# A change to a kernel

A Trainium2 kernel in raw Bass. Each change is traced through the code before it is run; then its result is given, and at the end why.

## The inputs

From the reference program:

~~~python
D_MODEL = 1024
BATCH = 1
SEQ = 512
DEPTH = 2
N_MIXERS = 2
PLE_DIM = 256
CONV_DIM = D_MODEL
CONV_WIDTH = 31
HEAD_DIM = 64
HEADS_PER_GROUP = 8
DILATION_GROUPS = ((128, 1), (512, 4), (2048, 16))
N_GROUPS = len(DILATION_GROUPS)
QKV_DIM = N_GROUPS * HEADS_PER_GROUP * HEAD_DIM
ATTN_OUT_DIM = HEADS_PER_GROUP * HEAD_DIM
BLOCK = 128
ROPE_THETA = 500000.0
ROT_DIM = HEAD_DIM // 4
EPS = 1e-6
NEG_INF = -1e30
N_CONV_LAYERS = (DEPTH + 1) // 2
N_ATTN_LAYERS = DEPTH // 2
OUT_SCALE = (2.0 * DEPTH) ** -0.5
PLE_SCALE = 0.5
DEPTH_2 = 1
CHUNK = 64
ATT_HEADS = 8
ATT_KV_HEADS = 2
ATT_HEAD_DIM = 64
IDX_HEADS = 8
IDX_HEAD_DIM = 64
TOPK_MAX = 256
Q_BLOCK = 128
MLSTM_HEADS = 4
MLSTM_QK_DIM = 64
MLSTM_V_DIM = 128
CONV_WIDTH_2 = 4
MIX_A = ATT_HEADS * ATT_HEAD_DIM
MIX_B = MLSTM_HEADS * MLSTM_V_DIM
D_FF = 2816
D_IN = sum(SPLIT_WIDTHS)
_drawn_inputs = setup_inputs
def setup_inputs(seed=0):
    out = dict(first_inputs(seed))
    for name, value in second_inputs(seed + 1).items():
        if name != "x":
            out[name + "_2"] = value
    return out
def setup_inputs(seed=0):
    import zlib
    import numpy as np
    out = dict(_drawn_inputs(seed))
    spreads = {}
    factors = {'norm_g': 7.191,
     'conv_dw_b': 5.406,
     'conv_ln_g': 8.0,
     'conv_ln_b': 8.0,
     'attn_q_norm': 8.0,
     'attn_k_norm': 8.0,
     'ple_norm_g': 33.731,
     'ffn1_norm_2': 5.276,
     'mix_norm_2': 3.849,
     'q_norm_2': 94.389,
     'k_norm_2': 92.637,
     'idx_k_norm_2': 112.232,
     'conv_b_2': 28.871,
     'b_i_2': 200.0,
     'b_f_2': 39.472,
     'm_head_norm_2': 64.0,
     'ffn2_norm_2': 23.702}
    for name, (base, spread) in spreads.items():
        noise = np.random.default_rng([zlib.crc32(name.encode()), seed]).standard_normal(out[name].shape)
        drawn = base * np.exp(spread * noise) if base else spread * noise
        out[name] = __import__('jax').numpy.asarray(drawn.astype(out[name].dtype))
    for name, factor in factors.items():
        out[name] = (out[name] * factor).astype(out[name].dtype)
    return out
~~~

## The kernel

This version passes the check below. Parts that the changes do not touch are left out, as marked.

~~~python
from collections import defaultdict
from contextlib import ExitStack, contextmanager
import numpy as np
import concourse.bass as bass
from concourse import mybir
P = 128
S = 512
D = 1024
KC = D // P
RING = 4
AHEAD = 3
EPS = 1e-6
# ... lines 13 to 17 left out
HEAD = 64
GROUPS = 3
TOPK = 128
MH = 4
NQ = S // P
# ... lines 23 to 61 left out
class Counts:
    def __init__(self):
        self.n, self.rate, self.i = defaultdict(int), {}, None
    def at(self, sem, off=0):
        v = self.n.get(sem, 0) + off
        if self.i is not None and self.rate.get(sem, 0):
            if v <= 0 and not isinstance(sem, str):
                raise ValueError(f"a wait in a loop against {v}: {sem.name}")
            return self.i * self.rate[sem] + v
        return v
    def up(self, sem, by=1):
        self.n[sem] = self.n.get(sem, 0) + by
        return self.at(sem)
    @contextmanager
    def repeat(self, eng, times, rates):
        before = dict(self.n)
# ... lines 78 to 80 left out
            yield i
        self.i = None
        made = {s: v - before.get(s, 0) for s, v in self.n.items() if v != before.get(s, 0)}
        if made != {s: r for s, r in rates.items() if r}:
            raise ValueError("rates: " + str({(s if isinstance(s, str) else s.name): r for s, r in made.items()}))
# ... lines 86 to 93 stand in the diff
PAIRS = UNITS // 2
IDX_TILE = 5
HEAD_SUMS = {2: ("c", 0), 3: ("c", 2), 4: ("h", 0), 5: ("c", 3), 6: ("c", 4), 7: ("h", 1), 8: ("c", 5),
             10: ("h", 2), 13: ("h", 3)}
MIX_TILES = (("v", 3), ("kv", 0), ("q", 0), ("o", 0), ("q", 1), ("q", 2), ("o", 1), ("q", 3), ("kv", 2), ("o", 2),
# ... lines 99 to 107 left out
SPARSE_UNITS = [(c, half, b) for b in range(NQ) for c in range(4) for half in range(2)]
BAND = [(HALF_BAND * b, min(HALF_BAND * b + HEAD, P)) for b in range(NQ)] + [(0, P)] * 2
BAND_AT = [HEAD * b for b in range(NQ)] + [NQ * HEAD, NQ * HEAD + P]
PT_COLUMNS = NQ * HEAD + 2 * P
WINDOW = 2 * P
QB = P // NQ
TIMES = {"chunk": 4 * len(QK_TILES), "unit": 4 * UNITS, "pair": 4 * PAIRS}
def build(nc, weights, x_in, ple_in, pos_in, params_in, consts_in, masks_in, out, spill):
    ctx = ExitStack()
    with ctx:
# ... lines 118 to 132 left out
        w_hi = sb("w_hi", [P, RING, D], F32R)
        w_lo = sb("w_lo", [P, RING, D])
        par = sb("par", [P, PARAM_ROW])
        con = sb("con", [P, NCONST])
        sq = sb("sq", [P, 2, S])
        tmp = sb("tmp", [P, 2, S])
# ... lines 139 to 141 left out
        rx = sb("rx", [P, S])
        ps = ctx.enter_context(nc.psum_tensor("ps", [P, 8, S], F32))
# ... lines 144 to 147 left out
        ident = const("ident")
        ones = const("ones")
        head_ones = const("head_ones")
        with ExitStack() as s_first:
# ... lines 152 to 162 left out
            _, _, _, rp = scope(("rp_Y", [P, KC, S], F32), ("rp_G", [P, KC, S], F32), ("rp_raw", [P, 4, S], F32),
# ... lines 164 to 171 left out
        with ExitStack() as s_mix:
# ... lines 173 to 179 left out
            with ExitStack() as s_ml:
                ml_U, ml_k, ml_m, ml_h, ml_EB, ml_cT = [s_ml.enter_context(nc.sbuf_tensor(n, sh, F32)) for n, sh in (
# ... lines 182 to 188 left out
        landed = [sem(f"landed{i}") for i in range(RING)]
# ... lines 190 to 195 left out
        lo_landed = [sem(f"lo_landed{i}") for i in range(RING)]
        tile_done = sem("tile_done")
        read_out = sem("read_out")
# ... lines 199 to 216 left out
        var_done = sem("var_done")
# ... lines 218 to 239 left out
        m_done = sem("m_done")
# ... lines 241 to 243 left out
        pt_done = sem("pt_done")
        o_done = sem("o_done")
        v_turned = sem("v_turned")
        v_copied = sem("v_copied")
# ... lines 248 to 269 left out
        def begin(k, stage):
            k.n[tile_done], k.n[read_out] = TILES0[stage], READ0[stage]
        def stage_end(eng, own, k, stage):
            for s, v in k.n.items():
                if stage == 9 and s in (s_done, m_done, e_done, p_done):
                    continue
                if v and s not in (tile_done, read_out, "prep", "tile") and s not in landed + lo_landed:
# ... lines 277 to 280 left out
            eng.drain().then_inc(ended[own], 1)
            k.up(ended[own])
            for other in ended:
                if other != own:
# ... lines 285 to 290 stand in the diff
            return ap.rearrange("p (l r) -> p r l", r=4)
        def residues(ap):
            return ap.rearrange("p (r l) -> p r l", r=4)
        def unit_rows(u):
            return slice(HEAD * (u % 2), HEAD * (u % 2) + HEAD), u // 2
        def by_block(ap):
            return ap.rearrange("p (m r l) -> p r m l", m=NQ, r=4)
# ... lines 298 to 304 stand in the diff
            if m < 2:
                return ds_kvi[:, m, :], ("k_norm2", "idx_norm")[m]
            return ds_U[:, m - 2, :], "q_norm2"
        def mix_out(s_):
# ... lines 309 to 314 left out
        def gate_a(n, width=None):
            t, n = (X, 4 + n) if n < 4 else (ga_late, n - 4)
            return t[:, n, :] if width is None else t[:, n:n + width, :]
# ... lines 318 to 331 left out
        V0 = GROUPS * 4
        def attention_over(k, chunk=(), unit=(), pair=()):
            for kind, sems in (("chunk", chunk), ("unit", unit), ("pair", pair)):
                for s in sems:
                    k.n[s] = k.n.get(s, 0) + TIMES[kind]
# ... lines 337 to 343 stand in the diff
            return t[:, bass.ds(j, 1), :]
        def flat(ap):
            return ap.rearrange("p a b -> p (a b)")
        def running_sums(c):
            return (cv_acc, tmp)[c % 2]
# ... lines 349 to 354 left out
        def _(sp):
            for q in (2, 3):
                sp.dma_start(X[:, 2 * q:2 * q + 2, :], x_in[:, 2 * q:2 * q + 2, :]).then_inc(x_loaded[q], 16)
            for u in range(RING):
                sp.dma_start(w_raw[:, u, :], weights[u]).then_inc(landed[u], 16)
            sp.wait_ge(lo_landed[1], 16)
# ... lines 361 to 364 left out
            with sp.Fori(1, n_tiles // RING) as i:
                for u in range(RING):
                    sp.wait_ge(lo_landed[u], 16 * i)
                    sp.dma_start(w_raw[:, u, :], weights[RING * i + u]).then_inc(landed[u], 16)
            for n in range(n_tiles // RING * RING, n_tiles + AHEAD):
                sp.wait_ge(lo_landed[n % RING], 16 * (n // RING))
                sp.dma_start(w_raw[:, n % RING, :], weights[n % N_TILES]).then_inc(landed[n % RING], 16)
# ... lines 372 to 376 left out
        def _(pool):
            def low(n):
                u = n % RING
                pool.wait_ge(hi_done, n + 1)
                pool.dma_start(w_lo[:, u, :], w_raw[:, u, :], accum_op=ALU.add).then_inc(lo_landed[u], 16)
# ... lines 382 to 409 left out
            for c in range(4):
                for j in range(SLOTS):
                    if j in QK_TILES:
# ... lines 413 to 418 left out
                        for h in range(2):
                            for to, of in ((0, 8), (8, 0)):
                                pool.dma_start(at_pair[h * HEAD + to:h * HEAD + to + 8, n % 2, :],
                                               raw[h * HEAD + of:h * HEAD + of + 8, :]).then_inc(pair_loaded[n % 2], 16)
# ... lines 423 to 426 left out
        def _(act):
# ... lines 428 to 432 left out
            def copy(out_ap, in_ap):
                return act.activation(out_ap, in_ap, ACT.Copy)
            def prep_hi():
# ... lines 436 to 438 left out
                if n >= RING:
                    act.wait_ge(tile_done, k.at("prep", 1 - RING))
                return copy(w_hi[:, s, :], w_raw[:, s, :])
            def prep_low():
                s = k.n.get("prep", 0) % RING
                act.activation(w_lo[:, s, :].bitcast(F32R), w_raw[:, s, :], ACT.Copy, scale=-1.0).then_inc(hi_done, 1)
                k.up("prep")
            def prep():
                prep_hi()
                prep_low()
            def prep_rates(tiles, **more):
                return {"prep": tiles, **{landed[s]: 4 * tiles for s in range(RING)}}
            def square(src):
# ... lines 452 to 454 left out
                act.activation(sq[:, n % 2, :], src, ACT.Square).then_inc(sq_done, 1)
# ... lines 456 to 467 left out
            def guess_var():
                act.wait_ge(var_done, k.up(var_done))
# ... lines 470 to 490 left out
            def split(dst, src_slot=None, src=None):
                act.wait_ge(tmp_done, k.up(tmp_done))
                copy(dst, tmp[:, src_slot, :] if src is None else src).then_inc(split_hi, 1)
                k.up(split_hi)
# ... lines 495 to 521 left out
            def ffn_up():
                logs()
                guess(4, 1.0 / D)
                with k.repeat(act, FF // 2, {scaled: 2, tmp_done: 2, gated: 2, split_hi: 2, **prep_rates(4)}) as i:
                    for j in range(2):
                        prep()
                        act.wait_ge(scaled, k.up(scaled))
                        act.activation(sq[:, j, :], sq[:, j, :], ACT.Silu).then_inc(gated, 1)
# ... lines 530 to 532 left out
                        copy(chunk(mid_hi, 2 * i + j), tmp[:, j:j + 1, :]).then_inc(split_hi, 1)
# ... lines 534 to 540 left out
            act.activation(sq[:, :, :], X[:, 4:6, :], ACT.Square).then_inc(first_squared, 1)
            act.wait_ge(x_loaded[3], 16)
            for j in range(2):
                act.activation(tmp[:, j, :], X[:, 6 + j, :], ACT.Square).then_inc(first_squared, 1)
# ... lines 545 to 556 left out
            copy(ex[:, 0:256].bitcast(F32R), col("taps", 0, 256)).then_inc(tap_hi, 1)
            act.wait_ge(tap_hi, 1)
            act.wait_ge(tap_low, 1)
            def conv_gate(c):
                act.wait_ge(tile_done, CONV_DONE["s", c])
# ... lines 562 to 571 left out
            for c in range(KC):
# ... lines 573 to 597 left out
                act.wait_ge(tile_done, CONV_DONE["g", c])
# ... lines 599 to 605 left out
            def projected(t):
                act.wait_ge(tile_done, k.up(tile_done))
                for q in range(2):
# ... lines 609 to 611 left out
                    copy(dst, src).then_inc(read_out, 1)
# ... lines 613 to 627 left out
            for c in range(KC + 1):
# ... lines 629 to 633 left out
                if c:
                    split(H_hi[:, c - 1, :], src=cv_Y[:, c - 1, :])
# ... lines 636 to 660 left out
            k.up(dve_out)
            normed = k.n[n_done]
            def exps(a, n):
                for u in pair_units(n):
                    act.wait_ge(m_done, UNITS * a + u + 1)
# ... lines 666 to 711 stand in the diff
                        act.wait_ge(tile_done, k.at(tile_done))
                        raw = at_raw[:, 6 * (c % 2) + QK_TILES.index(j), :]
# ... lines 714 to 725 stand in the diff
            begin(k, 5)
            act.dma_start(pl_P1[:, :, :], spill).then_inc(restored, 16)
            for m in range(4):
                new_x(2 * m, 2, G_hi, "ple_g1", read_out)
# ... lines 730 to 746 left out
            for c in range(KC):
                split(N_hi[:, c, :], c % 2)
# ... lines 749 to 751 left out
            k.up(tile_done, RAW_TILES)
            k.up(read_out, RAW_TILES)
            def exps(u):
                n = P * (SPARSE_UNITS[u][2] + 1)
                act.wait_ge(m_done, k.up(m_done))
                act.activation(ds_P[:, u % 2, 0:n], ds_P[:, u % 2, 0:n], ACT.Exp, bias=ds_st[:, u, 1:2],
                               accum_out=ds_st[:, u, 2:3]).then_inc(e_done, 1)
                k.up(e_done)
            for t in range(13):
                if t == 2:
                    act.wait_ge(small_turned, 1)
                    act.activation(IW[:, :, 0:8], ps[:, 4, :].rearrange("p (b r) -> p b r", r=P)[:, :, 0:8],
                                   ACT.Copy, scale=(HEAD ** -0.5) * (8 ** -0.5)).then_inc(small_copied, 1)
# ... lines 765 to 775 left out
                if t == 10:
                    act.wait_ge(small_turned, 2)
                    copy(ml_cT[:, :, 0:4], ps[:, 4, 0:16].rearrange("p (b h) -> p b h", h=4)).then_inc(small_copied, 1)
                if t == 12:
                    act.wait_ge(v_turned, V0 + 1)
                    copy(ml_U[:, 4, :], ps[:, 5, :]).then_inc(v_copied, 1)
# ... lines 782 to 791 left out
                if t >= RAW_TILES:
# ... lines 793 to 796 left out
                    act.wait_ge(tile_done, k.up(tile_done))
                    copy(first_out(t), ps[:, bank_of(TILES0[9] + t), :]).then_inc(read_out, 1)
                    k.up(read_out)
                if 0 <= t - 4 < MH:
# ... lines 801 to 803 left out
                    copy(ml_k[:, h, :], ps[HEAD:P, 7, :]).then_inc(qk_copied, 1)
# ... lines 805 to 812 left out
            for s_ in range(15):
# ... lines 814 to 816 left out
                if s_ == 10:
                    act.wait_ge(v_turned, V0 + MH + 1)
                    copy(ds_kvi[:, 2, :], ps[:, 7, :]).then_inc(v_copied, 1)
                if s_ < 3:
                    act.wait_ge(v_turned, V0 + s_ + 2)
                    copy(ml_U[:, 5 + s_, :], ps[:, 5 if s_ == 0 else 7, :]).then_inc(v_copied, 1)
# ... lines 823 to 848 left out
                if s_ < len(MIX_TILES):
                    act.wait_ge(tile_done, k.up(tile_done))
                    gate = MIX_TILES[s_][0] == "o"
# ... lines 852 to 923 left out
        def _(dve):
# ... lines 925 to 929 left out
            def prep():
                k.up("prep")
            def prep_rates(tiles):
                return {"prep": tiles}
# ... lines 934 to 976 left out
            def split(dst, src, hi):
                dve.wait_ge(split_hi, k.up(split_hi))
                dve.tensor_tensor(dst, src, hi.bitcast(F32), ALU.subtract).then_inc(split_lo, 1)
                k.up(split_lo)
# ... lines 981 to 1001 left out
                    dve.tensor_tensor(tmp[:, v, :], ps[:, bank_of(k.n["prep"] - AHEAD - 1), :], rx[:, :], ALU.mult)\
# ... lines 1003 to 1040 left out
                        dve.tensor_tensor(sq[:, j, :], ps[:, bank_of(k.n["prep"] - AHEAD - 1), :], rx[:, :],
                                          ALU.mult).then_inc(scaled, 1)
# ... lines 1043 to 1045 left out
                        dve.tensor_tensor(tmp[:, j, :], ps[:, bank_of(k.n["prep"] - AHEAD - 1), :], rx[:, :],
                                          ALU.mult).then_inc(read_out, 1)
# ... lines 1048 to 1077 left out
            def add_diag(c):
                if c < KC - 1:
                    dve.wait_ge(diag_out, c + 1)
                else:
                    dve.wait_ge(tile_done, CONV_DONE["d", c])
# ... lines 1083 to 1174 left out
            def gate(a):
                dve.wait_ge(o_done, UNITS * (a + 1))
                dve.wait_ge(gated, silus + a + 1)
                dve.tensor_tensor(by_residue(tmp[:, 0, :]), residues(ps[:, 6, :]), residues(at_SG[:, a % 2, :]),
                                  ALU.mult)\
                    .then_inc(tmp_done, 1)
                k.up(tmp_done)
                split(at_Yl[:, a, :], tmp[:, 0, :], at_Yh[:, a, :])
            def masked_pair(a, n):
                if a == 0 and n == 0:
                    dve.wait_ge(mask_loaded, 16)
                dve.wait_ge(s_done, PAIRS * a + n + 1)
                for u in pair_units(n):
                    st = at_st[:, u % 4, :]
                    link(dve.tensor_tensor_reduce(
                        out=unit_home(a, u), in0=ps[:, score_bank(a, u), :], in1=at_mask[:, unit_rows(u)[1], :],
                        scale=HEAD ** -0.5, scalar=TAKEN, op0=ALU.add, op1=ALU.max, accum_out=st[:, 0:1]))
                    dve.tensor_scalar(st[:, 1:2], st[:, 0:1], -1.0, None, ALU.mult).then_inc(m_done, 1)
            def normal_pair(a, n):
                for u in pair_units(n):
                    st, probs = at_st[:, u % 4, :], unit_home(a, u)
                    dve.wait_ge(e_done, UNITS * a + u + 1)
                    link(dve.reciprocal(st[:, 3:4], st[:, 2:3]))
                    dve.tensor_scalar(probs, probs, st[:, 3:4], None, ALU.mult).then_inc(p_done, 1)
            silus = k.n[gated]
            k.up(gated, 4)
# ... lines 1201 to 1237 stand in the diff
                        dve.wait_ge(pair_loaded[n % 2], 64 * (3 * c + n // 2 + 1))
                        dve.tensor_tensor(pair, pair, odd, ALU.mult)
                        link(dve.tensor_tensor(raw, raw, even, ALU.mult))
# ... lines 1241 to 1250 stand in the diff
            stage_end(dve, "dve", k, 4)
            begin(k, 5)
            link(dve.memset(var[:, :], 0.0))
            for m in range(4):
# ... lines 1255 to 1257 left out
                dve.wait_ge(tile_done, k.up(tile_done))
# ... lines 1259 to 1276 left out
            def first_raw(t):
                dve.wait_ge(tile_done, TILES0[9] + t + 1)
                dve.tensor_tensor(first_out(t), ps[:, bank_of(TILES0[9] + t), :], rx[:, :], ALU.mult)\
# ... lines 1280 to 1310 left out
            def masked(u):
# ... lines 1312 to 1320 left out
                dve.tensor_scalar(ds_st[:, u, 1:2], ds_st[:, u, 0:1], -1.0, None, ALU.mult).then_inc(m_done, 1)
# ... lines 1322 to 1377 left out
            for s_ in range(15):
                h, phase = divmod(s_, 3)
                if s_ - 1 in HEAD_SUMS:
                    dve.wait_ge(sq_used, k.up(sq_used))
                    dve.tensor_scalar(var[:, :], ps[:, 7, :], 1.0 / (P if HEAD_SUMS[s_ - 1][0] == "h" else HEAD), EPS,
                                      ALU.mult, ALU.add).then_inc(var_done, 1)
                    dve.wait_ge(var_done, k.up(var_done))
# ... lines 1385 to 1431 left out
            def gate(u):
                m = FILL[u][1]
                dve.wait_ge(tile_done, TILES0[10] + FILL_NO[u] + 1)
                dve.wait_ge(gated, sigmoids + m + 1)
                dve.tensor_tensor(mb[:, 2 * m:2 * m + 2, :], mb[:, 2 * m:2 * m + 2, :], ps[:, 0:2, :], ALU.mult)\
                    .then_inc(read_out, 1)
# ... lines 1438 to 1490 left out
        def _(pe):
            k = Counts()
            k.up(x_summed)
            def tile(groups, arriving=None, room=None, between=None):
# ... lines 1495 to 1497 left out
                for bank, first, last, blocks in groups:
                    if room is not None and bank in room:
                        pe.wait_ge(read_out, room[bank])
                    for n, (b, x_hi, x_lo) in enumerate(blocks):
# ... lines 1502 to 1505 left out
                        wh = w_hi[:, s, b * P:(b + 1) * P]
                        wl = w_lo[:, s, b * P:(b + 1) * P].bitcast(F32R)
                        for q, (w, x) in enumerate(((wh, x_hi), (wh, x_lo), (wl, x_hi))):
                            mm = pe.matmul(ps[:, bank, :], w, x, start=first and n == 0 and q == 0,
# ... lines 1510 to 1512 left out
            def two_tiles(banks, hi, lo, arriving, order, first_done=None):
# ... lines 1514 to 1516 left out
                for which, b in order:
# ... lines 1518 to 1520 left out
                    wh = w_hi[:, slots[which], b * P:(b + 1) * P]
                    wl = w_lo[:, slots[which], b * P:(b + 1) * P].bitcast(F32R)
                    for q, (w, x) in enumerate(((wh, hi), (wh, lo), (wl, hi))):
                        mm = pe.matmul(ps[:, banks[which], :], w, x[:, b, :], start=b == 0 and q == 0,
# ... lines 1525 to 1529 left out
            def first_tiles(arriving, late):
# ... lines 1531 to 1533 left out
                for n in range(KC + late):
                    for s in range(2):
# ... lines 1536 to 1542 left out
                        if n >= late:
# ... lines 1544 to 1546 left out
                            mm = pe.matmul(ps[:, s, :], w_lo[:, s, b * P:(b + 1) * P].bitcast(F32R), H_hi[:, b, :],
# ... lines 1548 to 1563 left out
            def pair(hi, lo, arriving=None):
# ... lines 1565 to 1599 left out
            def up():
                for u in range(2):
                    pe.wait_ge(read_out, k.at(read_out, -1))
                    tile([(bank_of(k.n["tile"]), True, True, blocks(H_hi, H_lo))], None if u else arrivals())
                    if u == 0:
                        norm()
                    tile([(bank_of(k.n["tile"]), True, True, blocks(H_hi, H_lo))])
                    k.up(read_out)
                with k.repeat(pe, FF // 2 - 1, {"tile": 4, read_out: 2, **{lo: 16 for lo in lo_landed}}):
                    for u in range(2):
                        pair(H_hi, H_lo)
                k.up(split_lo, FF)
# ... lines 1612 to 1629 left out
            for c in range(KC):
# ... lines 1631 to 1645 left out
                else:
                    pe.wait_ge(diag_made, c + 1)
                    for n, (yh, yl) in enumerate(shifted):
                        for q, (low, y) in enumerate(((0, yh), (0, yl), (1, yh))):
                            mm = pe.matmul(ps[:, 5, :], diag(c, low, n), y, start=n == 0 and q == 0,
                                           stop=n == NEAR_TAPS - 1 and q == 2)
                    mm.then_inc(diag_out, 1)
# ... lines 1653 to 1700 left out
            def near_scores(a, u, b):
                rows, r = unit_rows(u)
                q = 6 * (a % 2)
                out = ps[QB * b:QB * (b + 1), score_bank(a, u), 0:WINDOW].rearrange("p (j r l) -> p j r l", j=2, r=4)
                keys = residues(at_raw[rows, q + 1, :])
                queries = at_raw[rows, q, r * P + QB * b:r * P + QB * (b + 1)]
                if b > 0:
                    window = keys[:, :, QB * (b - 1):QB * (b + 1)].rearrange("p r (j l) -> p j r l", j=2)
                    return pe.matmul(out, queries, window, start=True, stop=True)
                return [pe.matmul(out[:, j], queries, keys[:, :, 0:QB], start=True, stop=True) for j in (1, 0)][-1]
            def far_scores(a, u, g, b):
                rows, r = unit_rows(u)
                q = 6 * (a % 2) + 2 * g
                at = WINDOW + (g - 1) * P
                return pe.matmul(ps[QB * b:QB * (b + 1), score_bank(a, u), at:at + P],
                                 at_raw[rows, q, r * P + QB * b:r * P + QB * (b + 1)],
                                 at_raw[rows, q + 1, r * P:(r + 1) * P], start=True, stop=True)
# ... lines 1718 to 1729 stand in the diff
                for g in (1, 2):
                    for b in (3, 2, 1, 0):
                        for u in pair_units(n):
                            mm = far_scores(a, u, g, b)
                mm.then_inc(s_done, 1)
            def two_values(a, first):
                if first == 0:
                    pe.wait_ge(v_copied, GROUPS * (a + 1))
                    if a:
                        pe.wait_ge(split_lo, gated_out + a)
                pe.wait_ge(pt_done, UNITS * a + first + 2)
                r = unit_rows(first)[1]
                for b in (4, 5, 0, 1, 2, 3):
                    for u in (first, first + 1):
                        rows = unit_rows(u)[0]
                        g, v = (0, b) if b < 4 else (b - 3, r)
# ... lines 1746 to 1752 stand in the diff
            def turn_probs(a, u):
                pe.wait_ge(p_done, UNITS * a + u + 1)
                probs = unit_home(a, u)
                for n, b in enumerate((1, 0, 2, 3)):
                    mm = pe.transpose(ps[:, turned_bank(u), n * P:(n + 1) * P], probs[:, b * P:(b + 1) * P], ident)
                mm.then_inc(t_done, 1)
            def turn_pair(a, n):
                if UNITS * a + 2 * n:
# ... lines 1761 to 1771 stand in the diff
                return mm
            for c in range(4):
                a = c - 1
                for j in range(SLOTS):
                    first = c == 0 and j == 0
                    pe.wait_ge(read_out, k.at(read_out, -1))
                    tile([(slot_bank(j), True, True, blocks(H_hi, H_lo))], arrivals() if first else None)
                    k.up(read_out)
                    if first:
                        pe.wait_ge(x_summed, k.at(x_summed))
# ... lines 1782 to 1840 stand in the diff
            squared(4)
            k.up(split_lo, KC)
            stage_end(pe, "pe", k, 5)
            begin(k, 6)
# ... lines 1845 to 1855 left out
            def turn_values(h, bank):
                pe.wait_ge(read_out, k.at(read_out, -1))
                if h:
                    pe.wait_ge(v_copied, V0 + h)
                for b in range(NQ):
                    mm = pe.transpose(ps[:, bank, b * P:(b + 1) * P], ml_U[:, 4 + h, b * P:(b + 1) * P], ident)
                mm.then_inc(v_turned, 1)
            def index_pairs(b):
                def pair(n):
# ... lines 1865 to 1872 left out
                    for h in (n - 1, n):
                        rows = slice(HEAD * (h % 2), HEAD * (h % 2) + HEAD)
# ... lines 1875 to 1879 left out
            for t in range(13):
# ... lines 1881 to 1892 left out
                if t == 2:
                    pe.wait_ge(read_out, k.at(read_out, -2))
                    for b in range(NQ):
                        mm = pe.transpose(ps[:, 4, b * P:(b + 1) * P], ml_sm[:, b * P:(b + 1) * P], ident)
                    mm.then_inc(small_turned, 1)
# ... lines 1898 to 1912 left out
                if t == 9:
                    pe.wait_ge(rs_done, k.at(rs_done))
                    pe.wait_ge(gates_done, 1)
                    for b in range(NQ):
                        mm = pe.transpose(ps[:, 4, 4 * b:4 * b + 4], ml_g[:, 0, b * P:(b + 1) * P], ident[0:4, 0:4])
                    mm.then_inc(small_turned, 1)
# ... lines 1919 to 1922 left out
            def two_scores(first):
                if first:
                    pe.wait_ge(m_done, k.up(m_done, 2))
                for u in (first, first + 1):
                    c, half, b = SPARSE_UNITS[u]
                    rows = slice(HEAD * half, HEAD * half + HEAD)
                    pe.matmul(ps[:, 4 + u % 2, 0:P * (b + 1)], ds_U[rows, c, b * P:(b + 1) * P],
                              ds_kvi[rows, 0, 0:P * (b + 1)], start=True, stop=True).then_inc(s_done, 1)
                    k.up(s_done)
            for s_ in range(15):
# ... lines 1933 to 1942 left out
                if phase == 0 and h < MH:
                    if h == 0:
                        pe.wait_ge(small_copied, 2)
                        pe.wait_ge(v_copied, V0 + 2)
                    else:
                        pe.wait_ge(kq_done, NQ * h)
                    for n in range(2):
                        mm = pe.matmul(ps[:, 5 - n, :],
                                       ident[32 * n:32 * n + MH, 32 * n + h:32 * n + h + 1].to_broadcast([MH, P]),
                                       ml_m[32 * n:32 * n + MH, :], start=True, stop=True)
                    mm.then_inc(max_made, 1)
                if phase == 1 and h < MH:
                    pe.wait_ge(max_copied, h + 1)
                    pe.wait_ge(qk_copied, MH)
                    for b in range(NQ):
                        mm = pe.matmul(flat(ps[:, 4:7, :])[:, key_block(b)], ml_k[:, h, b * P:(b + 1) * P],
                                       ml_U[0:HEAD, h, b * P:S], start=True, stop=True)
                    mm.then_inc(kq_made, 1)
                if phase == 2 and h < MH:
                    if h:
                        pe.wait_ge(h_done, h)
                    for b in range(NQ):
                        pe.wait_ge(kq_done, NQ * h + b + 1)
                        for bank, w in ((2, ml_U[:, 4 + h, b * P:(b + 1) * P]), (3, ones)):
                            mm = pe.matmul(ps[:, bank, P * b:S], w, ml_E[:, key_block(b)], start=b == 0,
                                           stop=b == NQ - 1, skip_group_check=True)
                    mm.then_inc(sums_made, 1)
                if s_ == 9:
                    pe.wait_ge(var_done, k.at(var_done))
                    pe.wait_ge(read_out, k.at(read_out, -1))
                    for b in range(NQ):
                        mm = pe.transpose(ps[:, 7, b * P:(b + 1) * P], ds_kvi[:, 2, b * P:(b + 1) * P], ident)
                    mm.then_inc(v_turned, 1)
                if s_ in HEAD_SUMS:
# ... lines 1977 to 1980 left out
                    if s_ == 10:
                        pe.wait_ge(v_copied, V0 + MH + 1)
# ... lines 1983 to 2001 left out
            pe.wait_ge(var_done, k.at(var_done))
            for u in range(33):
                if u < 32:
                    b = SPARSE_UNITS[u][2]
                    pe.wait_ge(p_done, k.up(p_done))
                    for kb in range(b + 1):
                        mm = pe.transpose(ps[:, 6 + u % 2, kb * P:(kb + 1) * P],
                                          ds_P[:, u % 2, kb * P:(kb + 1) * P], ident)
                    mm.then_inc(t_done, 1)
# ... lines 2011 to 2015 left out
                if u:
                    c, half, b = SPARSE_UNITS[u - 1]
                    rows = slice(HEAD * half, HEAD * half + HEAD)
                    pe.wait_ge(pt_done, k.up(pt_done))
                    if u % 8 == 1 and b >= 2:
                        pe.wait_ge(split_lo, values + b - 1)
                    for kb in range(b + 1):
                        mm = pe.matmul(ps[rows, 2 + b % 2, c * P:(c + 1) * P],
                                       ds_kvi[:, 2, kb * P + rows.start:kb * P + rows.stop],
                                       ds_PT[:, (u - 1) % 2, kb * P:(kb + 1) * P], start=kb == 0, stop=kb == b)
                    mm.then_inc(o_done, 1)
# ... lines 2027 to 2079 left out
def _arrays(x, p, positions, norm_g, conv_w_in, conv_dw, conv_dw_b, conv_ln_g, conv_ln_b, conv_w_out, attn_w_in,
# ... lines 2081 to 2086 left out
    at = [0]
    def put(tiles):
        n, width = len(tiles), tiles.reshape(len(tiles), P, -1).shape[2]
        weights[at[0]:at[0] + n, :, :width] = tiles.reshape(n, P, width)
        at[0] += n
    def paired(a, b):
        return np.stack([_tiles(a), _tiles(b)], axis=1).reshape(-1, P, a.shape[0])
# ... lines 2094 to 2102 left out
    def ffn(gate, up, down):
        put(paired(gate[0], up[0]))
        put(long(down[0]))
    t = _tiles(conv_w_in[0])
    for kind, c in CONV_ORDER:
        if kind == "d":
# ... lines 2109 to 2111 left out
            put(diag)
        else:
            n = KC * "asg".index(kind) + c
            put(t[n:n + 1])
    put(wide(ple_w_proj[0]))
    put(wide(ple_w_proj[1]))
# ... lines 2118 to 2124 stand in the diff
    w = w_in_2[0]
    q, kk, v, iq, ik, iw, mx, mv, mi, mf, mo, ga, gb = np.split(
        w, np.cumsum([512, 128, 128, 512, 64, 8, 512, 512, 4, 4, 512, D]), axis=1)
    small = np.zeros((D, P), f)
    small[:, 0:8], small[:, 32:36], small[:, 64:68] = iw, mi, mf
# ... lines 2130 to 2133 left out
    for part in (small, mx, np.concatenate([ik, ik], axis=1), iq, mv[:, 0:3 * P]):
        put(_tiles(part))
    for kind, n in MIX_TILES:
        put(parts[kind][n:n + 1])
    for kind, n in FILL.values():
        put(parts[kind][n:n + 1])
    put(wide(w_proj_a_2[0][heads]))
    put(_tiles(w_out_2[0]))
# ... lines 2142 to 2183 left out
    which, key_res, key_l = (v.reshape(1, 1, WINDOW) for v in np.meshgrid(np.arange(2), np.arange(4), np.arange(QB), indexing="ij"))
# ... lines 2185 to 2197 left out
~~~

## The check

Each version is built for the chip and then run in the instruction-level simulator with its race detector on. The run must end, and the outputs must be finite and agree with the reference within bounds. A version can fail by a data race, a semaphore race, a deadlock, NaN or inf, wrong values, a read of memory that it has not written, or a refusal by the build. The simulator fills memory that was never written with NaN and refuses most reads of bytes that still belong to an earlier tile.

## Change 1, to the kernel above

~~~diff
--- before.py
+++ after.py
@@ -86,8 +86,9 @@
         for s, r in made.items():
             self.n[s] = before.get(s, 0) + r * times
 SLOTS = 10
-QK_TILES = (0, 1, 3, 4, 5, 6)
-V_TILES = (2, 7, 8)
+QK_TILES = (0, 1, 2, 3, 4, 5)
+GATE_TILE = 6
+V_TILES = (7, 8, 9)
 SUM_SLOT = {t + 1: n for n, t in enumerate(QK_TILES)}
 V_SLOT = {t + 1: g for g, t in enumerate(V_TILES)}
 UNITS = 8
@@ -285,6 +286,8 @@
                     eng.wait_ge(ended[other], k.up(ended[other]))
         def unit_home(a, u):
             return (at_raw if a == 3 and u // 2 % 2 else at_Sm)[:, u % 2, :]
+        def turned_home(a, u):
+            return at_raw[:, 2 + u % 2, :] if a == 3 and u // 2 % 2 else at_PT[:, u % 2, :]
         def pair_units(n):
             return (2 * n, 2 * n + 1)
         def by_residue(ap):
@@ -298,7 +301,7 @@
         def in_blocks(ap):
             return ap.rearrange("p (r m l) -> p r m l", m=NQ, r=4)
         def score_bank(a, u):
-            return (2, 3, 1, 7)[u % 4] if a == 3 else 2 + u % 2
+            return 2 + u % 2
         def turned_bank(u):
             return 4 + u % 2
         def dsa_chunk(m):
@@ -337,7 +340,7 @@
         def bank_of(tile):
             return (tile - TILES[0]) % 4
         def value_rows(c, g):
-            return at_SG[:, c % 2, :] if g == 1 else tmp[:, 1, :]
+            return sq[:, 1, :] if g == 1 else tmp[:, 1, :]
         def slot_bank(j):
             return 7 * (j % 2)
         def chunk(t, j):
@@ -666,46 +669,51 @@
                     st, probs = at_st[:, u % 4, :], unit_home(a, u)
                     act.activation(probs, probs, ACT.Exp, bias=st[:, 1:2], accum_out=st[:, 2:3]).then_inc(e_done, 1)
             def turned_out(a, n):
-                if UNITS * a + 2 * n:
-                    act.wait_ge(o_done, UNITS * a + 2 * n)
+                used = UNITS * a + 2 * n - 2 * (a == 3 and n > 0)
+                if used:
+                    act.wait_ge(o_done, used)
                 for u in pair_units(n):
                     act.wait_ge(t_done, UNITS * a + u + 1)
                     turned = ps[:, turned_bank(u), :]
                     bands = turned[:, 0:2 * (P + HALF_BAND)].rearrange("p (h x) -> p h x", h=2)[:, :, 0:P]
-                    copy(at_PT[:, u % 2, 0:NQ * HEAD].rearrange("p (b h q) -> p h b q", h=2, q=QB),
+                    home = turned_home(a, u)
+                    copy(home[:, 0:NQ * HEAD].rearrange("p (b h q) -> p h b q", h=2, q=QB),
                          bands.rearrange("p h (b q) -> p h b q", q=QB))
-                    copy(at_PT[:, u % 2, NQ * HEAD:PT_COLUMNS], turned[:, WINDOW:S]).then_inc(pt_done, 1)
+                    copy(home[:, NQ * HEAD:PT_COLUMNS], turned[:, WINDOW:S]).then_inc(pt_done, 1)
             def values_out(pair, v):
                 act.wait_ge(v_turned, GROUPS * pair + v + 1)
                 copy(at_V[:, 3 * (pair % 2) + v, :], ps[:, 1, :]).then_inc(v_copied, 1)
             for c in range(4):
                 a = c - 1
                 for j in range(SLOTS):
-                    prep()
                     if c == 0 and j == 0:
+                        prep()
                         logs()
                         guess(4, 1.0 / D)
-                    if a >= 0 and j < 9:
-                        if j % 2:
-                            exps(a, j // 2)
-                        elif j:
-                            turned_out(a, j // 2 - 1)
-                    if j - 1 in V_SLOT:
-                        values_out(c, V_SLOT[j - 1])
-                    if j == 0 and a >= 0:
-                        values_out(a, GROUPS - 1)
                     if j - 1 in SUM_SLOT:
                         k.up(sq_used)
                         guess_var()
+                    if j == 9:
+                        values_out(c, 0)
+                        exps(c, 0)
+                    if a >= 0:
+                        if j < 2:
+                            values_out(a, 1 + j)
+                        if j in (0, 2, 4, 6):
+                            turned_out(a, j // 2)
+                        if j in (1, 3, 5):
+                            exps(a, (j + 1) // 2)
+                        if j == 8:
+                            split(at_Yh[:, a, :], 0)
+                    if c or j:
+                        prep()
                     k.up(tile_done)
                     k.up(read_out)
-                    if j == 9:
+                    if j == GATE_TILE:
                         act.wait_ge(read_out, k.at(read_out))
                         act.activation(at_SG[:, c % 2, :], at_SG[:, c % 2, :], ACT.Silu).then_inc(gated, 1)
                         k.up(gated)
                         logs()
-                        if a >= 0:
-                            split(at_Yh[:, a, :], 0)
                     elif j in V_TILES:
                         pass
                     else:
@@ -714,12 +722,15 @@
                         copy(raw, ps[:, slot_bank(j), :]).then_inc(read_out, 1)
                         act.wait_ge(read_out, k.at(read_out))
                         square(raw)
-            values_out(3, GROUPS - 1)
-            exps(3, 0)
-            for n in range(PAIRS):
-                if n + 1 < PAIRS:
-                    exps(3, n + 1)
-                turned_out(3, n)
+            values_out(3, 1)
+            turned_out(3, 0)
+            exps(3, 1)
+            values_out(3, 2)
+            exps(3, 2)
+            turned_out(3, 1)
+            exps(3, 3)
+            turned_out(3, 2)
+            turned_out(3, 3)
             split(at_Yh[:, 3, :], 0)
             attention_over(k, unit=(m_done, e_done, t_done, pt_done, o_done), chunk=(n_done,))
             stage_end(act, "act", k, 4)
@@ -1201,37 +1212,20 @@
             for c in range(4):
                 a = c - 1
                 for j in range(SLOTS):
-                    pair_here = a >= 0 and j % 2 and j < 9
+                    pair = (c, 0) if j == 9 else (a, (j + 1) // 2) if a >= 0 and j in (1, 3, 5) else None
                     if j - 1 in SUM_SLOT:
                         head_var(1)
-                    if pair_here:
-                        masked_pair(a, j // 2)
+                    if pair is not None:
+                        masked_pair(*pair)
                     prep()
                     if c == 0 and j == 0:
                         newton(4, 1.0 / D, rx)
                         link(dve.tensor_scalar(ex[:, :], var[:, :], EPS, None, ALU.mult))
-                    if pair_here:
-                        normal_pair(a, j // 2)
-                    k.up(tile_done)
-                    k.up(read_out)
-                    if j == 9 or j in V_TILES:
-                        dve.wait_ge(read_out, k.at(read_out, -1))
-                        dve.wait_ge(tile_done, k.at(tile_done))
-                    if j == 9:
-                        dve.wait_ge(v_turned, GROUPS * c + 2)
-                        dve.tensor_tensor(at_SG[:, c % 2, :], ps[:, slot_bank(j), :], rx[:, :], ALU.mult).then_inc(read_out, 1)
-                        if a >= 0:
-                            gate(a)
-                    elif j in V_TILES:
-                        g = V_TILES.index(j)
-                        if g == 2 or g == 0 and c:
-                            dve.wait_ge(v_turned, GROUPS * c + (g == 2))
-                        out, u_t, rows = value_rows(c, g), ps[:, slot_bank(j), :], rx[:, :]
-                        if g == 0:
-                            out, u_t, rows = by_block(out), in_blocks(u_t), in_blocks(rows)
-                        dve.tensor_tensor(out, u_t, rows, ALU.mult).then_inc(read_out, 1)
                     if j - 1 in SUM_SLOT:
                         head_newton()
+                    if pair is not None:
+                        normal_pair(*pair)
+                    if j - 1 in SUM_SLOT:
                         n = SUM_SLOT[j - 1]
                         raw, pair = at_raw[:, 6 * (c % 2) + n, :], at_pair[:, n % 2, :]
                         even, odd = ((at_C[:, :], at_S[:, :]), (at_T[:, 0, :], at_T[:, 1, :]))[n % 2]
@@ -1241,10 +1235,25 @@
                         link(dve.tensor_tensor(raw, raw, pair, ALU.add))
                         dve.tensor_tensor(raw, raw, rs[:, :], ALU.mult).then_inc(n_done, 1)
                         dve.wait_ge(n_done, k.up(n_done))
-            masked_pair(3, 0)
-            for n in range(PAIRS):
-                if n + 1 < PAIRS:
-                    masked_pair(3, n + 1)
+                    k.up(tile_done)
+                    k.up(read_out)
+                    if j == GATE_TILE or j in V_TILES:
+                        dve.wait_ge(read_out, k.at(read_out, -1))
+                        dve.wait_ge(tile_done, k.at(tile_done))
+                    if j == GATE_TILE:
+                        dve.tensor_tensor(at_SG[:, c % 2, :], ps[:, slot_bank(j), :], rx[:, :], ALU.mult).then_inc(read_out, 1)
+                    elif j in V_TILES:
+                        g = V_TILES.index(j)
+                        if g == 2 or g == 0 and c:
+                            dve.wait_ge(v_turned, GROUPS * c + (g == 2))
+                        out, u_t, rows = value_rows(c, g), ps[:, slot_bank(j), :], rx[:, :]
+                        if g == 0:
+                            out, u_t, rows = by_block(out), in_blocks(u_t), in_blocks(rows)
+                        dve.tensor_tensor(out, u_t, rows, ALU.mult).then_inc(read_out, 1)
+                    if a >= 0 and j == 7:
+                        gate(a)
+            for n in range(1, PAIRS):
+                masked_pair(3, n)
                 normal_pair(3, n)
             gate(3)
             attention_over(k, unit=(m_done, e_done, p_done, t_done, o_done), pair=(s_done,))
@@ -1718,12 +1727,8 @@
             def pair_scores(a, n):
                 if n == 0:
                     pe.wait_ge(n_done, normed + len(QK_TILES) * (a + 1))
-                if a == 3 and n == 1:
-                    pe.wait_ge(v_copied, GROUPS * 4)
-                    pe.wait_ge(var_done, 4 * len(QK_TILES))
-                    pe.wait_ge(read_out, k.at(read_out))
-                elif UNITS * a + 2 * n:
-                    pe.wait_ge(m_done, UNITS * a + 2 * n - 2 * (a == 3 and n > 1))
+                if UNITS * a + 2 * n:
+                    pe.wait_ge(m_done, UNITS * a + 2 * n)
                 for b in (3, 2, 1, 0):
                     for u in pair_units(n):
                         near_scores(a, u, b)
@@ -1746,7 +1751,7 @@
                         q0, q1 = BAND[b]
                         mm = pe.matmul(ps[rows, 6, r * P + q0:r * P + q1],
                                        at_V[:, 3 * (a % 2) + g, v * P + rows.start:v * P + rows.stop],
-                                       at_PT[:, u % 2, BAND_AT[b]:BAND_AT[b] + q1 - q0], start=b == 4, stop=b == 3,
+                                       turned_home(a, u)[:, BAND_AT[b]:BAND_AT[b] + q1 - q0], start=b == 4, stop=b == 3,
                                        skip_group_check=True)
                         if b == 3:
                             mm.then_inc(o_done, 1)
@@ -1761,11 +1766,21 @@
                     pe.wait_ge(pt_done, UNITS * a + 2 * n)
                 for u in pair_units(n):
                     turn_probs(a, u)
+            def turn_values(c, g):
+                pe.wait_ge(read_out, k.at(read_out, 0 if (c, g) == (3, 2) else -1))
+                if g == 0:
+                    pe.wait_ge(var_done, len(QK_TILES) * (c + 1))
+                else:
+                    pe.wait_ge(v_copied, GROUPS * c + g)
+                for b in range(NQ):
+                    v = value_rows(c, g)
+                    mm = pe.transpose(ps[:, 1, b * P:(b + 1) * P], v[:, b * P:(b + 1) * P], ident)
+                mm.then_inc(v_turned, 1)
             def first_projection(n, pairs):
-                s = k.n["tile"] % RING
+                s = (k.n["tile"] + n // 2) % RING
                 for b in pairs:
-                    wh = w_hi[:, s, (4 * n + b) * P:(4 * n + b + 1) * P]
-                    wl = w_lo[:, s, (4 * n + b) * P:(4 * n + b + 1) * P].bitcast(F32R)
+                    at = (4 * (n % 2) + b) * P
+                    wh, wl = w_hi[:, s, at:at + P], w_lo[:, s, at:at + P].bitcast(F32R)
                     for q, (w, x) in enumerate(((wh, at_Yh), (wh, at_Yl), (wl, at_Yh))):
                         mm = pe.matmul(ps[:, n, :], w, x[:, b, :], start=b == 0 and q == 0, stop=b == 3 and q == 2,
                                        skip_group_check=True)
@@ -1782,59 +1797,63 @@
                         pe.matmul(residues(ps[:, 4, :]), ones, by_residue(var[:, :]), start=True, stop=True)\
                             .then_inc(x_totalled, 1)
                         k.up(x_totalled)
-                    if a >= 0 and j < 9:
-                        if j % 2:
-                            turn_pair(a, j // 2)
-                        else:
-                            if j:
-                                two_values(a, j - 2)
-                            if j < UNITS:
-                                pair_scores(a, j // 2)
+                    if j == 8:
+                        pair_scores(c, 0)
+                    if j == 9:
+                        if c == 3:
+                            pair_scores(3, 1)
+                        turn_pair(c, 0)
+                    if a >= 0:
+                        if j in (0, 2, 4):
+                            pair_scores(a, 1 + j // 2)
+                        if j in (1, 3, 5):
+                            two_values(a, j - 1)
+                            turn_pair(a, (j + 1) // 2)
+                        if j == 6:
+                            two_values(a, 2 * PAIRS - 2)
+                        if j == 0:
+                            turn_values(a, 2)
                     if j in V_SLOT:
-                        g = V_SLOT[j]
-                        pe.wait_ge(read_out, k.at(read_out, -1))
-                        if g == 2:
-                            pe.wait_ge(v_copied, GROUPS * c + 2)
-                        else:
-                            pe.wait_ge(var_done, len(QK_TILES) * c + (2, 6)[g])
-                        for b in range(NQ):
-                            v = value_rows(c, g)
-                            mm = pe.transpose(ps[:, 1, b * P:(b + 1) * P], v[:, b * P:(b + 1) * P], ident)
-                        mm.then_inc(v_turned, 1)
+                        turn_values(c, V_SLOT[j])
                     if j in SUM_SLOT:
                         n = len(QK_TILES) * c + SUM_SLOT[j]
                         if n:
                             pe.wait_ge(var_done, n)
-                        if j == 4 or j == 1 and c:
-                            pe.wait_ge(v_copied, GROUPS * c + (j == 4))
+                        if j == 1 and c:
+                            pe.wait_ge(v_copied, GROUPS * c)
                         sum_squares(0, 1, 1, head_ones)
-            pair_scores(3, 0)
-            pair_scores(3, 1)
-            for n in range(PAIRS):
-                turn_pair(3, n)
-                if n == 0:
-                    pair_scores(3, 2)
-                else:
-                    two_values(3, 2 * n - 2)
-                if n == 1:
-                    s = k.n["tile"] % RING
-                    pe.wait_ge(read_out, k.at(read_out, -1))
-                    pe.wait_ge(lo_landed[s], k.n[lo_landed[s]] + 16)
-                    first_projection(0, range(3))
-                    pair_scores(3, 3)
-            two_values(3, 2 * PAIRS - 2)
+            pe.wait_ge(read_out, k.at(read_out, -1))
+            for n in range(2):
+                s = (k.n["tile"] + n) % RING
+                pe.wait_ge(lo_landed[s], k.n[lo_landed[s]] + 16)
+            first_projection(0, range(3))
+            turn_values(3, 2)
+            pair_scores(3, 2)
+            two_values(3, 0)
+            turn_pair(3, 1)
+            pair_scores(3, 3)
+            first_projection(1, range(3))
+            turn_pair(3, 2)
+            two_values(3, 2)
+            turn_pair(3, 3)
+            two_values(3, 4)
+            two_values(3, 6)
             attention_over(k, unit=(m_done, p_done, t_done, pt_done, o_done), pair=(s_done,), chunk=(r0_done, rs_done, n_done, var_done))
             k.up(split_lo, 4)
             stage_end(pe, "pe", k, 4)
             begin(k, 5)
-            first_projection(1, range(3))
+            for n in (2, 3):
+                first_projection(n, range(3))
             pe.wait_ge(split_lo, k.at(split_lo))
-            first_projection(0, (3,))
-            first_projection(1, (3,)).then_inc(tile_done, 1)
-            k.up(lo_landed[k.n["tile"] % RING], 16)
-            k.up("tile")
-            k.up(read_out)
-            for m in range(1, 4):
+            for n in range(4):
+                mm = first_projection(n, (3,))
+                if n % 2:
+                    mm.then_inc(tile_done, 1)
+            for _ in range(2):
+                k.up(lo_landed[k.n["tile"] % RING], 16)
+                k.up("tile")
+                k.up(read_out)
+            for m in range(2, 4):
                 pe.wait_ge(read_out, k.at(read_out, -1))
                 tile([(2 * (m % 2) + n, True, True, blocks(at_Yh, at_Yl, n=4, first=4 * n)) for n in range(2)])
                 k.up(read_out)
@@ -2118,7 +2137,7 @@
     put(_tiles(conv_w_out[0]))
     put(_tiles(ple_w_gate[0]))
     t = _tiles(attn_w_in[0])
-    put(np.stack([t[n] for c in range(4) for n in [s + c for s in (0, 12, 24, 4, 16, 8, 20, 28, 32, 36)]]))
+    put(np.stack([t[n] for c in range(4) for n in [s + c for s in (0, 12, 4, 16, 8, 20, 36, 24, 28, 32)]]))
     put(wide(attn_w_out[0]))
     put(_tiles(ple_w_gate[1]))
     ffn(ffn1_w_gate_2, ffn1_w_up_2, ffn1_w_down_2)
~~~

### Trace

1. Hunks in order.
 - Constants: `QK_TILES=(0..5)`, `GATE_TILE=6`, `V_TILES=(7,8,9)`; so `SUM_SLOT={1:0,...,6:5}` and `V_SLOT={8:0,9:1,10:2}`.
 - `turned_home`: for a=3 and odd pairs, turned probabilities go to `at_raw[:,2+u%2,:]`.
 - `score_bank`: always 2+u%2.
 - `value_rows`: g==1 uses `sq[:,1,:]` instead of `at_SG`.
 - ACT: new order of exps, turned_out, values_out, prep, gate split; new tail.
 - DVE: pair (c,0) at j=9, gate(a) at j=7, norm work moved before the tile evacuation.
 - PE: `pair_scores` waits, `turn_values`, `first_projection` over four banks and two weight slots, new schedule and tail.
 - Host: new weight order.

2. Weight order. The old list (0,12,24,4,16,8,20,28,32,36) with old QK (0,1,3,4,5,6) gives q/k starts 0,12,4,16,8,20, V starts 24,28,32 and gate 36. The new list puts 0,12,4,16,8,20 at slots 0–5, 36 at slot 6 and 24,28,32 at slots 7–9. This matches.

3. `wide(attn_w_out[0])` and `first_projection`. A wide tile is 1024 columns, 8 blocks of 128. The untouched later calls `tile([... blocks(at_Yh, at_Yl, n=4, first=4*n) for n in range(2)])` use one slot for two outputs. The new code uses slot tile+n//2 and offset 4*(n%2)+b. Output n lands in bank n, and m=1 should use banks 2 and 3 by `2*(m%2)+n`. This matches. Counts: two `tile`, two `read_out`, two `tile_done`; the loop starts at m=2. Its `read_out` wait at -1 for m=2 asks for m=0 to be read out. Matches.

4. Tail slots. `wait_ge(lo_landed[s], k.n[lo_landed[s]]+16)` is made for both slots before either is used. At the tail 40 tiles of stage 4 are done. prep runs AHEAD=3, so tiles tile+0..+2 are prepared by the last ACT preps. Both are available. Slots are released by `tile_done`, so nothing overwrites them.

5. PE slot by slot; the order inside the slot is projection tile, then attention work. For c=0, j=8: projection of tile 8 into bank 0, then `pair_scores(0,0)` waits `n_done` ≥ normed+6. DVE makes the sixth n_done at j-1=5, where SUM_SLOT has j=6 as the sum: `SUM_SLOT[j-1]` with j=7 gives n=5. DVE at j=7 does this before evacuating tile 7. It needs PE's sum at j=6. That is available.
 For a=0, n=0 the m_done wait is skipped; for (1,0) it is m_done ≥ 8. Banks 2,3 were last read by masked_pair(0,3), done at DVE j=5 of c=1. Fine.

6. PE c=0, j=8 continued: `turn_values(0,0)`: read_out at -1 after k.up. Whether k counts tile 8 with k.up(read_out) already done is printed: yes, so -1 means tile 7 evacuated, i.e. value rows g=0 written. It also waits var_done ≥ 6 because bank 1 holds head sums. j=9: `pair_scores` none for c=0, `turn_pair(0,0)` waits p_done ≥ 1. DVE at j=9 does masked_pair(0,0), normal_pair(0,0), then evacuates tile 9. ACT at j=9: values_out(0,0) needs v_turned 1, from PE j=8; exps(0,0) needs m_done. No cycle. Then turn_values(0,1): read_out -1 is tile 8, v_copied ≥ 1. DVE tile 8: g=1, no v_turned wait, writes `sq[:,1,:]`.

7. `sq[:,1,:]` as value row. Who else uses sq? ACT `square(raw)` writes sq[:,n%2,:] for QK tiles, six per chunk, so n=5 uses slot 1 (if the start is even; that line is left out). DVE writes slot 1 at j=8, after var_done 6, which DVE itself made through the PE sum at j=6. PE has read it. Next chunk: square of QK tile j=1 writes sq slot 1, after PE's turn_values(c,1) at j=9. ACT at next chunk j=0 does values_out(a,1), waiting v_turned 3c+2. Ordered.

8. `tmp[:,1,:]` for g=0 and g=2. DVE g=2 at j=9 waits v_turned ≥ 3c+1: g=0's read by PE is done. DVE g=0 at c≥1 waits v_turned ≥ 3c: the turn of (c-1,2), made by PE at j=0 of chunk c. Fine. gate(a) at j=7 writes tmp[:,0,:]; ACT split at j=8 reads tmp 0; the next gate is a chunk later with split(dst) waiting. Fine. Order inside j=7 on DVE: evacuate tile 7, then gate(a).

9. PE at j=0, c≥1: tile 0 into bank 0, then pair_scores(a,1): m_done ≥ 8a+2, made at DVE c-1 j=9. `turn_values(a,2)`: read_out -1 is the previous chunk's tile 9 evacuated; v_copied ≥ 3a+2 comes from ACT values_out(a,1) at j=0. ACT j=0: values_out(a,1) (v_turned 3a+2 from j=9), turned_out(a,0) (t_done from turn_pair(a,0) at j=9), prep, then copy. PE's tile 0 needs weights prepared earlier, AHEAD 3. Fine. turned_out(a,0) waits o_done ≥ 8a, made by two_values(a-1,6) at j=6. Fine.
 Bank 1 then: sum at j=1 waits v_copied ≥ 3c, made by ACT values_out(a,2) at j=1. ACT j=1 waits v_turned 3a+3 from PE j=0. Fine.

10. PE j=1: sum position: `two_values(a,0)` comes before the sum. It waits v_copied ≥ 3(a+1) (ACT j=1, whose guess_var is absent as j-1=0 is not in SUM_SLOT), and pt_done ≥ 8a+2 (ACT j=0). If a, split_lo ≥ gated_out+a, requiring gate(a-1) at DVE j=7 and ACT j=8. Fine. `turn_pair(a,1)` waits p_done 8a+3 from normal_pair(a,1), DVE at j=1: masked_pair(a,1) s_done from PE j=0; exps(a,1) at ACT j=1. ACT j=1: values_out(a,2) then exps. Fine. DVE at j=1 has no SUM. PE j=1 ends with sum 0; DVE j=2 consumes.

11. j=2: PE tile 2, pair_scores(a,2): m_done ≥ 8a+4, DVE j=1. Then sum. ACT j=2: guess_var waits var_done for sum at j=1 (PE j=1 done after turn_pair(a,1), which waits on DVE j=1 and ACT exps j=1). turned_out(a,1): waits o_done ≥ 8a+2 from two_values(a,0) at j=1 and t_done. Fine. j=3: two_values(a,2) pt_done ≥ 8a+4 from ACT j=2; turn_pair(a,2) p_done 8a+5: DVE j=3 head_var(1) first (sum of PE j=2), masked_pair(a,2) with s_done from PE j=2, head_newton needs ACT's guess at j=3 (before exps); normal_pair needs exps. PE j=3 tile waits read_out -1, tile 2. ACT copies QK tile 2 at j=2. No cycle. j=5 alike, j=6: two_values(a,6), pt_done ≥ 8a+8 from ACT j=6 turned_out(a,3), which needs o_done ≥ 8a+6 from two_values(a,4) at j=5. Good.
 The first=4 call at j=5 is j-1=4, needs pt_done 8a+6 from ACT j=4. Good.

12. at_st: u%4 rotation. masked_pair(a,n) writes rows reused from pair n-2, whose normal_pair is done on DVE earlier. Same engine WAR, which DVE's own waits (`link`, `e_done`) cover; ACT exps of that pair done through e_done. What orders that? For j=1, masked_pair(a,1) overwrites at_Sm used by pair 0, read by turn_pair(a,0) on PE at j=9. DVE waits s_done ≥ 4a+2, incremented by pair_scores(a,1) on PE at j=0, after the transposes; PE completes in order. For (3,1): at j=9 of c=3 PE runs `pair_scores(3,1)` BEFORE `turn_pair(3,0)`. Pair 1 with a==3 has u//2%2==1, so home is at_raw[:,0..1]. Different buffer. Pair (3,2) uses at_Sm: pair_scores(3,2) comes after turn_pair(3,0). Pair (3,3) uses at_raw 0,1: pair_scores(3,3) comes after turn_pair(3,1). Good.

13. at_raw[:,0..1] for a=3: a%2=1, so its q/k are at_raw 6..11; 0..5 belonged to chunk 2. Chunk 2's scores last read at j=4 of c=3. Homes 0,1 and 2,3 are free then. ACT writes at_raw 2,3 in turned_out(3,1) in the tail. PE scores for chunk 2 completed before t_done. Good. Width: at_raw rows are S=512 and PT_COLUMNS=256+256=512. Fit. dtype of at_PT against at_raw is left out; probabilities in at_raw were already used for scores in F32, and values use at_V, whose dtype is not printed. If at_PT and at_V were F32, at_raw is F32 as well. The copy writes without bitcast; both float reads are fine.

14. turned_out in a=3, n>0: o_done ≥ 24+2n-2. For n=1: writes at_raw 2,3, no prior user; but is the used value needed for the PSUM bank? No. n=2: writes at_PT 0,1, read by pair 0 (o_done 26): used=26. n=3: at_raw 2,3, read by pair 1 (o_done 28): used=28. Good.
 turn_pair overwrites banks 4,5 after pt_done ≥ 8a+2n. Tail: turn_pair(3,1) needs pt_done 26, ACT turned_out(3,0). Good.

15. Tail. PE: read_out at -1 (tile 8 out), so bank 0 free: last used by tile 8 at j=8 (even → bank 0). Projection n=0 into bank 0. Operands at_Yh[:, 0..2], at_Yl: Y 2 needs split_lo for chunk 2. two_values(3,0) waits split_lo ≥ gated_out+3, but first_projection(0, range(3)) precedes it now. Is split(2) awaited earlier? At c=3, DVE gate(2) at j=7 issues split, which waits ACT's split_hi at j=8 and increments split_lo. DVE is in order: the subtraction precedes j=8's evacuation of tile 8. PE's read_out -1 counts tile 8 read out, incremented by DVE after the split. DVE ops complete in FIFO order, and at_Yh was written by ACT before split_hi. So the order exists transitively.

16. Would that hold with DVE? gate(2) at j=7 waits split_hi from ACT j=8: ACT j=8 values: prep after split; split waits tmp_done. No cycle. PE's j=8 pair_scores(3,0) waits m_done 24 and n_done; neither depends on it. turn_values(3,0) waits read_out tile 7, before gate. Fine.
 gate needs o_done ≥ 8(a+1) from PE j=6 and gated silus+a+1: at_SG for chunk a, slot a%2. ACT's silu for chunk c at j=6 increments gated; a+1 met. at_SG[c%2] overwritten at chunk c j=6 by DVE: last reader gate(c-2), in chunk c-1 j=7. Good.

17. turn_values(3,2): read_out 0 offset needs tile 9 out, DVE j=9: g=2 waits v_turned ≥ 10, PE j=8. v_copied ≥ 11 from ACT values_out(3,1). Fine. Then pair_scores(3,2): m_done ≥ 28: pair 1's masked, DVE tail n=1, s_done 14 from PE j=9. Good. pair_scores(3,1) at j=9 waits m_done ≥ 26, which DVE masked_pair(3,0) at j=9 gives; s_done 13 from j=8. Good. two_values(3,0): v_copied 12: ACT tail values_out(3,2) after exps(3,1): needs m_done; fine. turn_pair(3,1): p_done 27 after exps(3,1). exps(3,2) before turned_out(3,1): needs m_done for pair 2: DVE normal_pair(3,1) precedes masked(3,2), and e_done from exps(3,1). Good; PE pair_scores(3,2) precedes two_values. ACT turned_out(3,1) needs t_done 28 (PE after two_values(3,0), needing v_copied 12 already made) and o_done 26. pair_scores(3,3): m_done 30, DVE masked(3,2). ACT exps(3,3): e fine.

18. first_projection(1) into bank 1: bank 1 last held turn_values(3,2), read by ACT values_out(3,2), v_copied 12, awaited in two_values(3,0). Good. In stage 5, banks 2 and 3 take n=2,3 after stage_end. Banks 0,1 partial groups remain open: start flagged only at b=0, no other write there between. The turn_values(3,2) transposes in bank 1 precede. Good. Bank 7 holds tile 9; not reused.

19. Prep on ACT for j: moved after exps/turned. prep waits tile_done ≥ prep+1-RING, i.e. the tile before the current one. At slot j it prepares tile j+3 and needs tile j-1 done. PE tile j was prepared at slot j-3. No blocking. In DVE, is head_var before the previous ops fine: PE sum writes bank 1 at next slot after var_done. Sum at j=2 waits var_done n=1, DVE j=2 head_var. Bank 1 at j=8 waits var_done 6(c+1). Good.
 Single var buffer and ACT guess: head_var, ACT guess_var, DVE head_newton all in slot j. masked_pair between does not touch var. But `head_newton` precedes normal_pair, and `rs` is then used by the rotation after normal_pair. normal_pair touches no rs. `pair` is reassigned to a tile AP after use as a tuple: `normal_pair(*pair)` comes earlier; a fresh tuple is formed each slot. `if pair is not None` fine.

20. QK copy order: ACT writes raw at_raw 6(c%2)+index. At chunk c, it overwrites chunk c-2's; scores of c-2 finished in chunk c-1 by j=4. Scores of chunk 3's (3,0) read 6..11. For pool's pair DMA, `if j in QK_TILES` follows the constant; at_pair slot n%2 is read by DVE at SUM slot; wait `64*(3c+n//2+1)` unchanged. Pool now loads consecutively; its waits are in left-out lines and previously consecutive tiles 3–6 ran alike. DVE rotates raw in place after the pool DMA and after square's read through var.

21. Values g=0 at c: V tile 7's at_V slot 3(c%2) written by ACT j=9 in chunk c; readers two_values(c-2) are done in chunk c-1. Good. The removal of `at_SG` from `value_rows` leaves no reader of value rows there. Stage 5 sq parity unaffected.

22. Forecast: no fault found; riskiest is the early first_projection reading at_Yl for chunk 2, closed by the tile 8 `read_out` that DVE issues after the split. Unseen lines (dtypes of at_PT and at_raw, pool waits) carry the remaining risk, so the version is expected to pass.

Verdict before the run: it passes the check (chance of passing: 77 in 100).

### Result

The version failed with a semaphore race.

~~~text
SemaphoreRace: PE (I-8091) waits for semaphore $125 read_out >= 46, which can be met by DVE (I-4328) (incremented it to 46) and also by Activation (I-1564) (incremented it to 47): on hardware the wait may pass after either.
~~~

## Trying a fix

PE waits for `read_out` >= 46; DVE's increment makes 46 and Activation's makes 47, unordered. DVE evacuates tile 9 now that `V_TILES` is (7, 8, 9), and Activation copies tile 0 of the next chunk. Tile 0's matmuls wait only for tile 8 to be out, so `tile_done` does not order that copy after DVE's increment. The waits at PE are `turn_values(a, 2)` in slot 0 and the projection of tile 1. Formerly slot 9 held the gate, and Activation waited for its `read_out` before the Silu; moving the gate to `GATE_TILE = 6` removed that order. `v_turned` and `t_done` in slot 0 do not restore it. That 46 is chunk 0's tile 9 is likely. The repair tried here orders every slot 0 copy after tile 9's increment. Other handovers hold: DVE waits at -1, and Activation follows itself.

~~~diff
--- before.py
+++ after.py
@@ -719,4 +719,6 @@
                     else:
                         act.wait_ge(tile_done, k.at(tile_done))
+                        if c and j == 0:
+                            act.wait_ge(read_out, k.at(read_out, -1))
                         raw = at_raw[:, 6 * (c % 2) + QK_TILES.index(j), :]
                         copy(raw, ps[:, slot_bank(j), :]).then_inc(read_out, 1)
~~~

After `k.up(read_out)`, offset -1 names tile 9 of the previous chunk, so Activation's increment now follows DVE's in all three chunk changes. No count moves. No cycle arises: DVE's tile 9 needs `v_turned` from slot 8 and exps that Activation issued in slot 9, never the copy of tile 0. The remaining risk is a fault in the reordered tail or in unprinted lines that this race hid. Chance of passing: 80 in 100.

The patched version passed the check.

The run confirms that the race is gone and that no fault hidden behind it fails the check; the patched version was not run on a chip. The wait cures the fault and keeps every part of the change. It gives up an overlap: Activation's copy of tile 0 may no longer run before DVE has read out tile 9. PE could instead wait at offset 0 of `read_out` before projecting tile 0.

## Why change 1 failed

The code and the message decide the case: where the increments of two engines can each meet a wait, its count proves only a number. An increment that a wait did not count is harmless when it is ordered after that wait or after the increments that the wait counted. Before the change, ACT's own wait for the gate at `j == 9` gave the second order.

A chip would be exposed too. PE could transpose `tmp[:, 1, :]` while DVE still writes it, or overwrite bank 7 before tile 9 is read. Whether the timing occurs is not run.

The trace in hindsight. Step 9 failed. It wrote "read_out -1 is the previous chunk's tile 9 evacuated", taking the count for the event without asking who else could raise `read_out` to that value. Its own list of ACT's work at slot 0 ends in "prep, then copy", and that copy is the other increment. `guess_var` gives no order there, as `j - 1` is not in `SUM_SLOT`. Step 19 followed ACT's order but asked about weights, banks, `var` and `rs`, not about `read_out`.

Step 5 first puts the sixth `n_done` at "j-1=5". It is made at j=7, where `SUM_SLOT[6]` is 5, as the same step goes on to say. Step 11 says that PE's tile at j=3 waits for tile 2 to be read out. The wait stands before `k.up(read_out)`, so `k.at(read_out, -1)` there covers tile 1, the last user of the same bank 7; the slip is harmless. The `read_out` waits of steps 15 and 17 stand: after the last chunk no ACT increment of `read_out` follows in this stage's printed code. Step 17 is wrong on one number: `turned_out(3, 1)` has `used` = 24 + 2 - 2 = 24, as the formula in step 14 gives, so it needs `o_done` 24 and not 26. This is harmless too.

To carry over. When slots are reordered and two engines increment one counting semaphore, check every handover between them, the wrap from last slot to first included: where the later engine's increment can meet a wait in the earlier one's place, it must be ordered after the earlier one's increment, or after every wait that counts on that earlier increment.
